# A change to a kernel

A Trainium2 kernel in Tile for eight cores. Each change is traced through the code before it is run; then its result is given, and at the end why.

## The inputs

From the reference program:

~~~python
D_MODEL = 1024
BATCH = 1
SEQ = 2048
DEPTH = 1
CHUNK = 64
D_MIX = D_MODEL
HEAD_DIM = 64
N_HEADS_A = 8
N_HEADS_B = 8
D_A = N_HEADS_A * HEAD_DIM
D_B = N_HEADS_B * HEAD_DIM
SG_BLOCK = 128
Q_BLOCK = 128
D_FF = 2816
CONV_W = 3
EPS = 1e-6
D_IN = 2 * D_A + 3 * D_B + N_HEADS_B
kernel_name = "hymba_gmlp_fox_convffn"
_drawn_inputs = setup_float32
def setup_float32(seed: int = 0) -> dict:
    key = jax.random.key(0)
    ks = jax.random.split(key, 14)
    L = DEPTH
    nrm = jax.random.normal
    return {
        "x": nrm(ks[0], (BATCH, SEQ, D_MODEL), jnp.float32),
        "norm_mix_g": 1.0 + 0.02 * nrm(ks[1], (L, D_MODEL), jnp.float32),
        "w_in": nrm(ks[2], (L, D_MODEL, D_IN), jnp.float32) * D_MODEL ** -0.5,
        "f_bias": 3.0 + 0.5 * nrm(ks[3], (L, N_HEADS_B), jnp.float32),
        "sg_ln_g": 1.0 + 0.02 * nrm(ks[4], (L, N_HEADS_A, HEAD_DIM), jnp.float32),
        "sg_w": nrm(ks[5], (L, N_HEADS_A, SG_BLOCK, SG_BLOCK), jnp.float32) * SG_BLOCK ** -0.5,
        "sg_b": 1.0 + 0.1 * nrm(ks[6], (L, N_HEADS_A, SG_BLOCK), jnp.float32),
        "w_out": nrm(ks[7], (L, D_MIX, D_MODEL), jnp.float32) * D_MIX ** -0.5,
        "norm_ffn_g": 1.0 + 0.02 * nrm(ks[8], (L, D_MODEL), jnp.float32),
        "w_up": nrm(ks[9], (L, D_MODEL, 2 * D_FF), jnp.float32) * D_MODEL ** -0.5,
        "w_conv": nrm(ks[10], (L, CONV_W, 2 * D_FF), jnp.float32) * CONV_W ** -0.5,
        "b_conv": 0.02 * nrm(ks[11], (L, 2 * D_FF), jnp.float32),
        "w_down": nrm(ks[12], (L, D_FF, D_MODEL), jnp.float32) * D_FF ** -0.5,
        "norm_final_g": 1.0 + 0.02 * nrm(ks[13], (D_MODEL,), jnp.float32),
    }
def setup_float32(seed=0):
    import zlib
    import numpy as np
    out = dict(_drawn_inputs(seed))
    spreads = {}
    factors = {'norm_mix_g': 3.347,
     'sg_ln_g': 7.966,
     'norm_ffn_g': 12.255,
     'b_conv': 24.799,
     'norm_final_g': 20.645,
     'sg_b': 2.865}
    for name, (base, spread) in spreads.items():
        noise = np.random.default_rng([zlib.crc32(name.encode()), seed]).standard_normal(out[name].shape)
        drawn = base * np.exp(spread * noise) if base else spread * noise
        out[name] = __import__('jax').numpy.asarray(drawn.astype(out[name].dtype))
    for name, factor in factors.items():
        out[name] = (out[name] * factor).astype(out[name].dtype)
    return out
def setup_inputs():
    return {k: jnp.asarray(v).astype(jnp.bfloat16) for k, v in setup_float32(0).items()}
~~~

## The kernel

This version passes the check below. Parts that the changes do not touch are left out, as marked.

~~~python
import numpy as np
import concourse.bass as bass
from concourse import mybir
from concourse.kernels.custom_comms.operand import get_peer_info
from concourse.libnrt import PhysicalAddress, logical_to_physical_core_id
BF = mybir.dt.bfloat16
F32 = mybir.dt.float32
AF = mybir.ActivationFunctionType
ALU = mybir.AluOpType
AX = mybir.AxisListType
NEG = -1.0e30
# ... lines 12 to 18 stand in the diff
    ET = mybir.EngineType
    with tc.manual_schedule(engines={ET.PE, ET.Activation, ET.DVE, ET.SP}):
        _kernel(tc, ins, outs)
def _kernel(tc, ins, outs):
    nc = tc.nc
    out = outs[0]
    V, S, P, T = nc.vector, nc.scalar, nc.gpsimd, nc.tensor
    SYNC = mybir.DependencyInfo(mybir.DependencyClass.Sync, mybir.DependencyReason.DATA)
    def gate(dma, on):
        tc.add_manual_dep(dma.ins, on.ins.name, SYNC, reason="pace the weight loads")
    cpool_cm = tc.sbuf_pool(name="const", bufs=1)
    cpool = cpool_cm.__enter__()
    big_cm = tc.sbuf_pool(name="big", bufs=1)
    big = big_cm.__enter__()
    WO, LATE, X2 = 45056, 45056 + 16384, 45056 + 16384 + 24576
    xs = cpool.tile([128, 2, 1024], BF, name="xs")
    ident = cpool.tile([128, 128], BF, name="ident")
    mask_ts = cpool.tile([128, 128], BF, name="mask_ts")
    mask_st = cpool.tile([128, 128], BF, name="mask_st")
    w_out = big.tile([128, 8, 1024], BF, name="w_out", offset=WO)
    o_last = big.tile([128, 4, 7, 256], BF, name="o_last", offset=WO)
    w_up = [cpool.tile([128, 8, 2, 256], BF, name=f"w_up{c}") for c in range(8)]
    w_up += [big.tile([128, 8, 2, 256], BF, name=f"w_up{c}", offset=LATE + 8192 * (c - 8)) for c in range(8, 11)]
    x2 = big.tile([128, 2, 1024], F32, name="x2", offset=X2)
    prm_a = cpool.tile([128, 24], F32, name="prm_a")
    prm_b = cpool.tile([128, 88], F32, name="prm_b")
    prm_c = cpool.tile([128, 88], F32, name="prm_c")
# ... lines 46 to 52 stand in the diff
    w_qk = [big.tile([128, 8, 512], BF, name=f"w_qk{w}", offset=8320 + 8192 * w) for w in range(2)]
    w_ua = [big.tile([128, 8, 512], BF, name=f"w_ua{w}", offset=8320 + 16384 + 8192 * w) for w in range(2)]
    PT = [big.tile([128, n * 512], BF, name=f"PT{n}", offset=o) for n, o in ((8, 0), (7, 8192), (6, 15360), (5, 21504))]
    w_dn = [big.tile([128, 2, 1024], BF, name=f"w_dn{c}", offset=4096 * c) for c in range(11)]
    r8 = lambda ap: ap.rearrange("(k p) -> k p", p=128)
    prm_in_a = cpool.tile([24, 128], BF, name="prm_in_a")
    fb = cpool.tile([128, 8], BF, name="fb")
    nc.scalar.dma_start(out=prm_in_a[0:8, :], in_=r8(ins["norm_mix_g"][0]))
    nc.scalar.dma_start(out=fb[:], in_=ins["f_bias"][0].partition_broadcast(128))
    for m in range(2):
        nc.sync.dma_start(out=xs[:, m, :], in_=ins["x"][0, m * 128:(m + 1) * 128, :])
    w_in = ins["w_in"][0].rearrange("(k p) c -> p k c", p=128)
    nc.sync.dma_start(out=w_vf[:], in_=w_in[:, :, 2048:2568])
    for w in range(2):
# ... lines 67 to 79 stand in the diff
        ones = sp.tile([128, 128], F32, name="ones")
        negtri = sp.tile([128, 128], F32, name="negtri")
        negone = sp.tile([128, 128], F32, name="negone")
        lng = big.tile([128, 512], BF, name="lng", offset=LATE + 20544)
        sgw = big.tile([128, 8, 128], BF, name="sgw", offset=LATE + 21568)
        S.preload_act_table_set("natural_log_exp_and_others")
# ... lines 86 to 89 left out
        V.memset(eps[:], EPS)
# ... lines 91 to 94 left out
        P.dma_start(out=sel[:], in_=nc.inline_tensor(sel_np, name="sel_tab")[:, :])
        P.affine_select(out=ident[:], in_=ones[:], pattern=[[-1, 128]], compare_op=ALU.is_equal, fill=0.0, base=0,
                        channel_multiplier=1)
        P.affine_select(out=negtri[:], in_=negone[:], pattern=[[1, 128]], compare_op=ALU.is_ge, fill=0.0, base=0,
                        channel_multiplier=-1)
        wps0 = ps_t("warm_ps")
        def warm_up(n):
            for _ in range(n):
                T.matmul(wps0[:, 0:512], lhsT=warm[:, 0:128], rhs=warm[:], start=True, stop=True)
# ... lines 104 to 109 left out
        qT = big.tile([128, 2048], BF, name="qT", offset=LATE)
        kT = big.tile([128, 2048], BF, name="kT", offset=LATE + 4096)
        vr = big.tile([128, 16, 65], BF, name="vr", offset=LATE + 8192)
        q_snd = big.tile([64, 8, 256], BF, name="q_snd", offset=LATE + 10272)
        k_snd = big.tile([64, 8, 256], BF, name="k_snd", offset=LATE + 14368)
        c_snd = sp.tile([24, 256], BF, name="c_snd")
        v_snd = big.tile([128, 8, 2, 65], BF, name="v_snd", offset=LATE + 18464)
        pair = lambda x: float(np.array([x * 0x10001], np.uint32).view(np.float32)[0])
        one2, mone2 = pair(0x3F80), pair(0xBF80)
        P.memset(kT[64:128, :].bitcast(F32), 0.0)
        P.memset(qT[64:128, :].bitcast(F32), 0.0)
        P.memset(qT[64:70, :].bitcast(F32), one2)
        P.memset(kT[96:98, :].bitcast(F32), mone2)
        P.memset(v_snd[:, :, :, 64:65], 1.0)
        zeros = sp.tile([128, 128], BF, name="zeros")
        V.memset(zeros[:], 0.0)
        V.memset(mhalf[:], -0.5)
        V.memset(halo_r[:, 0, :], 0.0)
        P.affine_select(out=mask_ts[:], in_=zeros[:], pattern=[[-1, 128]], compare_op=ALU.is_ge, fill=NEG, base=0,
                        channel_multiplier=1)
        P.affine_select(out=mask_st[:], in_=zeros[:], pattern=[[1, 128]], compare_op=ALU.is_ge, fill=NEG, base=0,
                        channel_multiplier=-1)
        P.dma_start(out=sgw[:], in_=ins["sg_w"][0].rearrange("h t s -> t h s"))
        P.dma_start(out=prm_in_a[8:16, :], in_=r8(ins["norm_ffn_g"][0]))
        P.dma_start(out=prm_in_a[16:24, :], in_=ins["sg_b"][0])
        junk = sp.tile([128, 1024], BF, name="junk")
        ss = sp.tile([128, 2], F32, name="ss")
        rs = sp.tile([128, 2], F32, name="rs")
        xn = sp.tile([128, 2, 1024], BF, name="xn")
        hT = sp.tile([128, 8, 256], BF, name="hT")
        tpa = ps_1("tpa", BF)
        T.transpose(tpa[:, 0:8], prm_in_a[0:8, :], ident[0:8, 0:8])
        S.activation(out=junk[:], in_=xs[:, 0, :], func=AF.Square, accum_out=ss[:, 0:1])
        V.tensor_tensor_reduce(out=xn[:, 1, :], in0=xs[:, 1, :], in1=xs[:, 1, :], scale=1.0, scalar=0.0, op0=ALU.mult,
                               op1=ALU.add, accum_out=ss[:, 1:2])
        S.activation(out=rs[:], in_=ss[:], func=AF.Ln, bias=eps[:], scale=1.0 / 1024)
        S.activation(out=rs[:], in_=rs[:], func=AF.Exp, scale=-0.5)
        warm_up(2)
        tps = []
        for m in range(2):
            V.tensor_scalar(out=xn[:, m, :], in0=xs[:, m, :], scalar1=rs[:, m:m + 1], scalar2=None, op0=ALU.mult)
            tp = ps_2("tpx", BF)
            tps.append(tp)
            for k in range(8):
                T.transpose(tp[:, k * 128:(k + 1) * 128], xn[:, m, k * 128:(k + 1) * 128], ident[:])
        warm_up(4)
        V.tensor_copy(out=prm_a[:, 0:8], in_=tpa[:, 0:8])
        for hh in range(2):
            V.tensor_tensor(
                out=hT[:, 4 * hh:4 * hh + 4, 0:128],
                in0=tps[0][:, 512 * hh:512 * hh + 512].rearrange("p (k t) -> p k t", k=4),
                in1=prm_a[:, 4 * hh:4 * hh + 4].unsqueeze(2).to_broadcast([128, 4, 128]),
                op=ALU.mult,
            )
        for k in range(8):
            S.activation(out=hT[:, k, 128:256], in_=tps[1][:, k * 128:(k + 1) * 128], func=AF.Copy, scale=prm_a[:, k:k + 1])
# ... lines 166 to 168 left out
        fps = ps_1("fps")
        vps = ps_2("vps")
        for m in range(2):
            for k in range(8):
                T.matmul(vps[:, m * 512:(m + 1) * 512], lhsT=hT[:, k, m * 128:(m + 1) * 128], rhs=w_vf[:, k, 0:512],
                         start=(k == 0), stop=(k == 7))
            for k in range(8):
                T.matmul(fps[:, m * 8:m * 8 + 8], lhsT=hT[:, k, m * 128:(m + 1) * 128], rhs=w_vf[:, k, 512:520],
                         start=(k == 0), stop=(k == 7))
        V.tensor_tensor(out=fa[:], in0=fps[:, 0:16].rearrange("p (m h) -> p m h", m=2),
                        in1=fb[:].unsqueeze(1).to_broadcast([128, 2, 8]), op=ALU.add)
        S.activation(out=fe[:], in_=fa[:], func=AF.Abs)
        S.activation(out=fe[:], in_=fe[:], func=AF.Exp, scale=-1.0)
        S.activation(out=fe[:], in_=fe[:], func=AF.Ln, bias=1.0)
        V.scalar_tensor_tensor(out=ls[:], in0=fa[:], scalar=0.0, in1=fe[:], op0=ALU.min, op1=ALU.subtract)
# ... lines 184 to 206 left out
        for w, snd in ((0, q_snd), (1, k_snd)):
            scl = 0.125 if w == 0 else 1.0
            for cp in range(2):
                ps = ps_1("qkps")
# ... lines 211 to 215 left out
                for e in range(2):
                    src = ps[64 * e:64 * e + 64, :].rearrange("p (c t) -> p c t", c=2)
                    dst = snd[:, 4 * e + 2 * cp:4 * e + 2 * cp + 2, :]
# ... lines 219 to 224 left out
        with tc.collective(replica_groups=GROUPS, shared_outs=[qT[0:64, :], kT[0:64, :], kT[67:70, :], vr[:]], sems=3) as cc:
            s_c, s_qk, s_v = cc.sems
            n_c = cc.remote_dma_broadcast_einops(
                kT[67:70, :].rearrange("p (r t) -> p r t", r=8), c_snd[:], remote_sem=s_c, rearrange="R (S a) t -> S a R t")
            nv = cc.remote_dma_broadcast_einops(
                vr[:].rearrange("p (r m) d -> p r (m d)", r=8), v_snd[:].rearrange("p s m d -> p s (m d)"),
                remote_sem=s_v, rearrange="R p S f -> S p R f")
            n = cc.remote_dma_broadcast_einops(
                qT[0:64, :].rearrange("p (r t) -> p r t", r=8), q_snd[:], remote_sem=s_qk, rearrange="R p S f -> S p R f")
            n += cc.remote_dma_broadcast_einops(
                kT[0:64, :].rearrange("p (r t) -> p r t", r=8), k_snd[:], remote_sem=s_qk, rearrange="R p S f -> S p R f")
# ... lines 236 to 245 left out
        def ua(half, dst, m, k0=0, k1=8):
            if k0 == 0:
                ua_ps[half, m] = ps_2("uaps")
            ps = ua_ps[half, m]
# ... lines 250 to 258 left out
        pre = sp.tile([128, 8], F32, name="pre")
# ... lines 260 to 265 left out
        P.memset(pre[:], 0.0)
        P.memset(selr[64:70, :], 1.0)
        P.memset(selr[64:67, :], 0.0)
        def offsets():
            V.tensor_copy(out=tot[64:70, :], in_=kT[64:70, :].rearrange("p (r t) -> p r t", r=8)[:, :, 255])
            V.tensor_tensor_scan(out=pre[64:70, 1:8], data0=ones[64:70, 0:7], data1=tot[64:70, 0:7], initial=0.0,
                                 op0=ALU.mult, op1=ALU.add)
            ops = ps_1("ops")
            T.matmul(ops[:, 0:8], lhsT=selr[64:70, :], rhs=pre[64:70, :], start=True, stop=True)
            r3 = slice(64, 67)
            V.tensor_copy(out=oh[r3, :], in_=ops[r3, 0:8])
            V.scalar_tensor_tensor(out=o1[r3, :], in0=oh[r3, :], scalar=sel[r3, 0:1], in1=ops[r3, 0:8], op0=ALU.mult, op1=ALU.add)
            V.tensor_copy(out=om[r3, :], in_=o1[r3, :])
            for e in range(2):
                V.scalar_tensor_tensor(out=ol2[r3, :, e], in0=om[r3, :], scalar=sel[r3, 1:2], in1=o1[r3, :],
                                       op0=ALU.mult, op1=ALU.add)
            V.tensor_copy(out=kT[r3, :].bitcast(F32).rearrange("p (r t) -> p r t", r=8),
                          in_=ol2[r3].rearrange("p r e -> p (r e)").bitcast(F32).unsqueeze(2).to_broadcast([3, 8, 128]))
        def sg_mu(m):
            V.tensor_reduce(out=mu[:, 8 * m:8 * m + 8], in_=hv(va)[:, 8 * m:8 * m + 8, :], axis=AX.X, op=ALU.add)
# ... lines 286 to 289 left out
        def sg_cen():
            sg_mu(1)
            V.tensor_scalar(out=mu[:], in0=mu[:], scalar1=1.0 / 64, scalar2=None, op0=ALU.mult)
            P.tensor_tensor(out=hv(cen), in0=hv(va), in1=mu[:].unsqueeze(2).to_broadcast([128, 16, 64]), op=ALU.subtract)
        def sg_sq():
            S.activation(out=va[:], in_=cen[:], func=AF.Square)
        def sg_gain(x):
            m, c = x // 2, slice(256 * (x % 2), 256 * (x % 2) + 256)
            P.tensor_tensor(out=cen[:, m, c], in0=cen[:, m, c], in1=lng[:, c], op=ALU.mult)
        def sg_var():
            V.tensor_reduce(out=var[:], in_=hv(va), axis=AX.X, op=ALU.add)
        def sg_vn():
            S.activation(out=var[:], in_=var[:], func=AF.Ln, bias=eps[:], scale=1.0 / 64)
            S.activation(out=var[:], in_=var[:], func=AF.Exp, scale=-0.5)
        def sg_vn2():
            V.tensor_tensor(out=hv(vn), in0=hv(cen), in1=var[:].unsqueeze(2).to_broadcast([128, 16, 64]), op=ALU.mult)
        def sg_wT():
            tpw = ps_1("tpw", BF)
            for h in range(8):
                T.transpose(tpw[:, h * 128:(h + 1) * 128], sgw[:, h, :], ident[:])
            V.tensor_copy(out=wT[:].rearrange("p h t -> p (h t)"), in_=tpw[:])
            P.memset(wT[64:128, :, 0:64], 0.0)
        def conv_prm():
            tpb = ps_1("tpb", BF)
            T.transpose(tpb[:, 0:88], prm_in_b[:], ident[0:88, 0:88])
            T.transpose(tpb[:, 128:216], prm_in_c[:], ident[0:88, 0:88])
            T.transpose(tpb[:, 256:280], prm_in_a[:], ident[0:24, 0:24])
            V.tensor_copy(out=prm_a[:, 8:24], in_=tpb[:, 264:280])
# ... lines 318 to 320 left out
        reduces = []
        pm_of, ov_of, rec_of, p2_of = {}, {}, {}, {}
        def p1_chunk(g, i, b0, b1):
            if g not in pm_of:
                pm_of[g] = sp.tile([128, 2, 4], F32, name="pm", tag="pm", bufs=3)
            ps = ps_1("p1")
            n = (b1 - b0) * 128
            diag = b1 == i + 1
            T.matmul(ps[:, 0:n], lhsT=qT[:, i * 128:(i + 1) * 128], rhs=kT[:, b0 * 128:b1 * 128], start=True, stop=not diag)
            if diag:
                T.matmul(ps[:, n - 128:n], lhsT=ident[:], rhs=mask_ts[:], start=False, stop=True)
            r = V.tensor_reduce(out=pm_of[g][:, i % 2, b0 // 4:b0 // 4 + 1], in_=ps[:, 0:n], axis=AX.X, op=ALU.max)
            reduces.append((n, r))
        def p1_max(g):
            nc_ = g // 2 + 1
            nm = sp.tile([128, 2], F32, name="nm", tag="nm", bufs=2)
            V.tensor_reduce(out=nm[:], in_=pm_of[g][:, :, 0:nc_], axis=AX.X, op=ALU.max)
            P.tensor_copy(out=nm3[:, 2 * g:2 * g + 2, 0], in_=nm[:])
            P.tensor_tensor(out=nm3[:, 2 * g:2 * g + 2, 1], in0=nm[:], in1=nm3[:, 2 * g:2 * g + 2, 0], op=ALU.subtract)
        def rowmax(g):
            tr = sp.tile([128, 2, 32], BF, name="tr", tag="tr", bufs=2)
            V.transpose(out=tr[:], in_=nm3[:, 2 * g:2 * g + 2, :])
            rows = qT[96:98, g * 256:(g + 1) * 256].rearrange("p (i q r) -> p i q r", i=2, q=4)
            for q in range(4):
                P.tensor_copy(out=rows[:, :, q, :], in_=tr[32 * q:32 * q + 2, :, :])
        def p2_half(g, c, h):
            if h == 0:
                p2_of[g, c] = ps_2("p2")
            ps = p2_of[g, c]
# ... lines 350 to 352 left out
            for b in range(4 * c + 2 * h, 4 * c + 2 * h + 2):
                diag = b >= 2 * g
                w = 128 if b == 2 * g + 1 else 256
                T.matmul(ps[:, n:n + w], lhsT=kT[:, b * 128:(b + 1) * 128], rhs=qT[:, q0 + 256 - w:q0 + 256],
                         start=True, stop=not diag)
                if diag:
                    T.matmul(ps[:, n:n + 128], lhsT=ident[:], rhs=mask_st[:], start=False, stop=True)
                n += w
            if h == 1 or 4 * c + 2 == 2 * g + 2:
# ... lines 362 to 371 stand in the diff
                o0 = b * 256 + (il * 128 if b < 2 * g + 1 else 0)
                T.matmul(ov[:, il * 65:il * 65 + 65], lhsT=pt[:, o0:o0 + 128], rhs=vr[:, b, :], start=(b == 0), stop=(b == i))
        def pv_rec(g):
            rec_of[g] = sp.tile([128, 2], F32, name="rec", tag="rec", bufs=2)
            V.reciprocal(out=rec_of[g][:], in_=ov_of[g][:, 0:130].rearrange("p (i d) -> p i d", i=2)[:, :, 64])
        def pv_norm(g):
            if g > 3:
                for il in range(2):
                    S.activation(out=o_snd[:, 2 * g + il, :], in_=ov_of[g][:, il * 65:il * 65 + 64], func=AF.Copy,
                                 scale=rec_of[g][:, il:il + 1])
            else:
                V.tensor_tensor(out=o_snd[:, 2 * g:2 * g + 2, :],
                                in0=ov_of[g][:, 0:130].rearrange("p (i d) -> p i d", i=2)[:, :, 0:64],
                                in1=rec_of[g][:].unsqueeze(2).to_broadcast([128, 2, 64]), op=ALU.mult)
        def attention(extra):
            p1 = [(g, i, b0, min(b0 + 4, i + 1)) for g in range(7, -1, -1) for i in (2 * g, 2 * g + 1) for b0 in range(0, i + 1, 4)]
            p2 = [(g, c, h) for g in range(7, -1, -1) for c in range((2 * g + 5) // 4) for h in range(2) if 4 * c + 2 * h < 2 * g + 2]
            pv = [(g, il, b0, min(b0 + 4, 2 * g + il + 1)) for g in range(7, -1, -1) for il in range(2)
                  for b0 in range(0, 2 * g + il + 1, 4)]
            pe = dve = act = pool = 0.0
            a_free, b_free = [0.0, 0.0, 0.0], [0.0, 0.0]
            ready_q, ready_p, normed, ov_at, later = {}, {}, {8: 0.0}, {}, []
# ... lines 394 to 399 stand in the diff
                    cand.append((min(a_free) + hop, 1))
                if p2:
                    g, c, h = p2[0]
                    if h:
                        t = 0.0
                    elif g in ready_q and (g > 3 or not left(pv, g + 4)):
                        t = max(ready_q[g], min(b_free) + hop)
                    else:
                        t = INF
# ... lines 409 to 416 stand in the diff
                        t = max(ready_p[g], normed[g + 1]) if g in ready_p and g + 1 in normed else INF
                    cand.append((t, 2))
                now = [k for t, k in cand if t <= pe]
                if now:
                    k = min(now)
                else:
                    t, k = min(cand + [(x[0], 9) for x in later])
                    assert t < INF
                    pe = max(pe, t)
# ... lines 426 to 431 stand in the diff
                    g, i, b0, b1 = p1.pop(0)
                    n = (b1 - b0) * 128
                    pe += n * 0.52 + (66 if b1 == i + 1 else 0)
                    x = a_free.index(min(a_free))
                    dve = max(dve, pe + hop) + 67 + 1.042 * n
                    a_free[x] = dve
                    p1_chunk(g, i, b0, b1)
                    lf = left(p1, g)
                    if not lf:
                        p1_max(g)
                        dve += 210
# ... lines 443 to 448 stand in the diff
                            nonlocal dve
                            rowmax(g)
                            dve = max(dve, t) + 140
                            ready_q[g] = dve + 950
                            if g == 0:
                                dve += 1200
                                extra["vn"]()
                                for x in range(3):
                                    later.append((dve + 300 + 1200 * x, lambda t, x=x: mix(t, x)))
                        later.append((dve + 550, move))
                    if (g, lf) in extra:
                        tp, tv = extra[g, lf]()
                        pe += tp
                        dve += tv
                elif k == 3:
                    g, c, h = p2.pop(0)
                    if h == 0:
                        bx = b_free.index(min(b_free))
# ... lines 467 to 469 left out
                    if n:
                        act = max(act, pe + hop) + 52 + n / 1.2
                        b_free[bx] = act
                    if not left(p2, g):
# ... lines 474 to 481 stand in the diff
                    if not left(pv, g):
                        def rec(t, g=g):
                            nonlocal dve
                            pv_rec(g)
                            dve = max(dve, t) + 77
                            later.append((dve + hop, lambda t, g=g: norm(t, g)))
                        def norm(t, g):
                            nonlocal act, dve
                            pv_norm(g)
                            if g > 3:
                                act = max(act, t) + 400
# ... lines 493 to 506 stand in the diff
                T.matmul(mx[:, h * 128:(h + 1) * 128], lhsT=wT[:, 4 * hh + h, :],
                         rhs=vn[:, :, 64 * (4 * hh + h):64 * (4 * hh + h) + 64], start=True, stop=True)
            for h4 in range(4):
                h = 4 * hh + h4
                V.scalar_tensor_tensor(
                    out=outa[:, :, 64 * h:64 * h + 64], in0=mx[:, h4 * 128:(h4 + 1) * 128].rearrange("p (m d) -> p m d", m=2),
                    scalar=prm_a[:, 16 + h:17 + h], in1=u[:, :, 64 * h:64 * h + 64], op0=ALU.add, op1=ALU.mult)
        def sg_out():
            tp = ps_1("tpo", BF)
            for m in range(2):
# ... lines 517 to 524 stand in the diff
        def u_part(x):
            ua(0, u, x // 4, 2 * (x % 4), 2 * (x % 4) + 2)
            if x == 7:
                S.preload_act_table_set("natural_log_exp_and_others")
        extra = {(7, 7 - x): lambda x=x: ex(lambda: u_part(x), 530, 0) for x in range(8)}
        extra[7, 6] = lambda: (sg_cen(), ex(lambda: u_part(1), 530, 700))[1]
        extra[7, 1] = lambda: (sg_sq(), ex(lambda: u_part(6), 530, 0))[1]
        for x, at in enumerate(((6, 6), (6, 2), (5, 4), (5, 0))):
            extra[at] = lambda x=x: ex(lambda: sg_gain(x), 0, 0)
        extra[5, 2] = lambda: ex(sg_wT, 530, 600)
        extra[4, 2] = lambda: ex(conv_prm, 150, 400)
        extra[3, 2] = lambda: ex(sg_var, 0, 1200)
        extra[2, 1] = lambda: ex(sg_vn, 0, 0)
        extra["vn"] = sg_vn2
# ... lines 539 to 546 stand in the diff
        early = [(w_out[:, 2 * h:2 * h + 2, :], wo[:, 2 * h:2 * h + 2, :]) for h in range(2)]
        wb = ins["w_out"][0, 512:1024, :].rearrange("(j s e d) c -> e s d j c", s=2, e=2, d=64)
        early += [(w_out[64 * s2:64 * s2 + 64, 4 + 2 * e:6 + 2 * e, :], wb[e, s2]) for e in range(2) for s2 in range(2)]
        ups = [[(w_up[c][:, :, a, :], up_g[:, :, a, 256 * c:256 * c + 256]) for a in range(2)] for c in range(11)]
        n_early = 5
        for c in range(n_early):
            early += ups[c]
        total = sum(cst for cst, _ in reduces)
        acc, marks = 0, []
        for cst, r in reduces:
            marks.append((acc / total, r))
            acc += cst
        for li, (dst, src) in enumerate(early):
            d = nc.sync.dma_start(out=dst, in_=src)
            gate(d, [r for f, r in marks if f <= 0.85 * li / len(early)][-1])
        o_rcv = sp.tile([128, 2, 8, 64], BF, name="o_rcv")
        with tc.collective(replica_groups=GROUPS, shared_outs=[o_rcv[:]], sems=1) as cc:
            (s_o,) = cc.sems
# ... lines 565 to 610 stand in the diff
            cc.wait_inc(s_h, n, acquire=[halo_r[:]])
        dns = [(w_dn[c][:], dn[:, 2 * c:2 * c + 2, :]) for c in range(11)]
        nc.sync.dma_start(out=gfin[:], in_=ins["norm_final_g"][:].partition_broadcast(128))
        late = dns[0:4]
        for c in range(n_early, 11):
            late += ups[c] + ([dns[c - 1]] if c - 1 >= 4 else [])
        late.append(dns[10])
        for li, (dst, src) in enumerate(late):
            d = nc.sync.dma_start(out=dst, in_=src)
            if li == 0:
                gate(d, arrive)
    pid = nc.vector.partition_id()
    pid_sp = nc.sync.partition_id()
    def to_first(cc, pieces):
        for arm in tc.SwitchCoreId([mybir.EngineType.Pool]):
# ... lines 626 to 628 left out
            if rank:
                info = get_peer_info(arm.pa, core(0))
                for sem, dst, src in pieces:
                    cc.remote_dma(dst[:, rank - 1, :], src, remote_sem=sem, pid=info.peer_pid,
                                  routing_id=info.peer_routing_id, dma_engine_mask=info.peer_dma_mask)
            else:
                total = sum(bin(get_peer_info(core(r), core(0)).peer_dma_mask).count("1") for r in range(1, 8))
# ... lines 636 to 651 stand in the diff
                V.scalar_tensor_tensor(out=y[:], in0=ps[:, 1:129], scalar=prm_b[:, 44 + c:45 + c], in1=y[:],
                                       op0=ALU.mult, op1=ALU.add)
                z = fp.tile([128, 128], BF if a else F32, name=f"z{a}", tag=f"z{a}", bufs=3)
                V.scalar_tensor_tensor(out=z[:], in0=ps[:, 0:128], scalar=prm_b[:, c:c + 1], in1=y[:], op0=ALU.mult, op1=ALU.add)
                zs.append(z)
            return zs
# ... lines 658 to 669 stand in the diff
            xg = fp.tile([128, 1024], F32, name="xg", tag="xg", bufs=1)
            jk = fp.tile([128, 1024], BF, name="jk", tag="jk", bufs=1)
            sf = fp.tile([128, 4], F32, name="sf", tag="sf", bufs=2)
            sm = fp.tile([128, 1], F32, name="sm", tag="sm", bufs=2)
            y = fp.tile([128, 1024], BF, name="yo", tag="yo", bufs=2)
            last = m == 0
            n = 2 if last else 4
# ... lines 677 to 683 stand in the diff
                P.tensor_tensor(out=xg[:, q(i)], in0=x3[:, q(i)], in1=gfin[:, q(i)], op=ALU.mult)
            def bias(i):
                P.tensor_scalar(out=sf[:, i:i + 1], in0=sf[:, i:i + 1], scalar1=EPS, scalar2=None, op0=ALU.add)
            def scale():
                for i in range(1, n):
                    P.tensor_tensor(out=sf[:, 0:1], in0=sf[:, 0:1], in1=sf[:, i:i + 1], op=ALU.add)
                P.tensor_tensor(out=sm[:], in0=sf[:, 0:1], in1=mhalf[:, 0:1], op=ALU.pow)
            def mul(i):
                if not last:
                    P.tensor_scalar(out=y[:, q(i)], in0=xg[:, q(i)], scalar1=sm[:, 0:1], scalar2=None, op0=ALU.mult)
                elif i < 2:
                    S.activation(out=y[:, q(i)], in_=xg[:, q(i)], func=AF.Copy, scale=sm[:, 0:1])
                else:
                    V.scalar_tensor_tensor(out=y[:, q(i)], in0=x3[:, q(i)], scalar=sm[:, 0:1], in1=gfin[:, q(i)],
                                           op0=ALU.mult, op1=ALU.mult)
# ... lines 699 to 710 left out
                        nc.sync.dma_start(out=o3[:, 0, :], in_=y[:])
                        nc.sync.dma_start(out=o3[:, 1:8, :], in_=o_first[:])
            f = lambda g, *i: lambda: [g(x) for x in i]
            if last:
                return [f(add, 0), f(square, 0), f(gain, 0, 1), f(bias, 0), f(add, 1), f(square, 1), scale, f(mul, 0, 2, 1, 3), send]
# ... lines 716 to 743 stand in the diff
~~~

## The check

Each version is built for the chip and then run in the instruction-level simulator with its race detector on. The run must end, and the outputs must be finite and agree with the reference within bounds. A version can fail by a data race, a semaphore race, a deadlock, NaN or inf, wrong values, a read of memory that it has not written, or a refusal by the build. The simulator fills memory that was never written with NaN and refuses most reads of bytes that still belong to an earlier tile. Tile gives a tile its slot at its first write; tiles of one tag take their slots in the order in which the code first writes them, while other ready work may be reordered; a deadlock over slots is found when the kernel is built. The race detector takes semaphore waits and drains, with what follows from them, as order. Queue order serves between TensorE's matmuls and transposes, except in the row-tile case below; on another engine it does not order a compute instruction's write after an earlier compute instruction's read, whatever the distance. It also counts as data races, when nothing orders them, two engines on one PSUM bank and 32-partition quadrant, reads included; two matmuls from different row tiles of one tiling mode into one bank and quadrant; and two Pool instructions in which different Q7 cores both read or both write the same 16 partitions, the cores being counted from each operand's start partition. A wait on an engine's compute instruction covers its earlier compute instructions. Most reads of SBUF or PSUM bytes last written under another tensor's name are refused, padding included.

## Change 1, to the kernel above

~~~diff
--- before.py
+++ after.py
@@ -12,7 +12,6 @@
 EPS = 1e-6
 GROUPS = [list(range(8))]
 NJ = 22
-LAG = 6
 def input_shard_spec():
     return {"x": (None, ("core_a", "core_b", "hbm"), None)}
 def kernel(tc, ins, outs):
@@ -46,7 +45,7 @@
     gfin = cpool.tile([128, 1024], BF, name="gfin")
     eps = cpool.tile([128, 1], F32, name="eps")
     mhalf = cpool.tile([128, 1], F32, name="mhalf")
-    h2T = cpool.tile([128, 8, 258], BF, name="h2T")
+    hm = [[cpool.tile([128, 4, 130], BF, name=f"hm{m}{h}") for h in range(2)] for m in range(2)]
     halo_s = cpool.tile([128, 16], BF, name="halo_s")
     halo_r = cpool.tile([128, 9, 16], BF, name="halo_r")
     w_vf = big.tile([128, 8, 520], BF, name="w_vf", offset=0)
@@ -67,13 +66,21 @@
         nc.sync.dma_start(out=w_qk[w][:], in_=w_in[:, :, 1024 + 512 * w:1536 + 512 * w])
     for w in (1, 0):
         nc.sync.dma_start(out=w_ua[w][:], in_=w_in[:, :, 512 * w:512 * w + 512])
-    with tc.sbuf_pool(name="st1", bufs=1) as sp, tc.psum_pool(name="psA", bufs=1) as pp:
+    pp_cm = tc.psum_pool(name="ps", bufs=1)
+    pp = pp_cm.__enter__()
+    turn = {"n": 0, "A": 0, "B": 0}
+    def bank(b, name, dt=F32, n=1):
+        turn["n"] += 1
+        return pp.tile([128, (512 if dt == F32 else 1024) * n], dt, name=f"{name}_{turn['n']}", offset=2048 * b)
+    with tc.sbuf_pool(name="st1", bufs=1) as sp:
         def ps_1(name, dt=F32):
-            return pp.tile([128, 512 if dt == F32 else 1024], dt, name=name, tag="A", bufs=3)
+            turn["A"] += 1
+            return bank((turn["A"] - 1) % 3, name, dt)
         def ps_2(name, dt=F32):
-            return pp.tile([128, 1024 if dt == F32 else 2048], dt, name=name, tag="B", bufs=2)
+            turn["B"] += 1
+            return bank(3 + 2 * ((turn["B"] - 1) % 2), name, dt, 2)
         def ps_t(name, dt=F32):
-            return pp.tile([128, 512 if dt == F32 else 1024], dt, name=name, tag="T", bufs=1)
+            return bank(7, name, dt)
         prm_in_b = sp.tile([88, 128], BF, name="prm_in_b")
         prm_in_c = sp.tile([88, 128], BF, name="prm_in_c")
         sel = sp.tile([128, 2], F32, name="sel")
@@ -362,10 +369,11 @@
                 S.activation(out=pt[:, c * 1024:c * 1024 + n], in_=ps[:, 0:n], func=AF.Exp)
                 return n
             return 0
+        in_t = lambda g: g > 3 or g == 1
         def pv_part(g, il, b0, b1):
             pt = PT[(7 - g) % 4]
             if g not in ov_of:
-                ov_of[g] = ps_t("ov") if g > 3 else ps_1("ov")
+                ov_of[g] = ps_t("ov") if in_t(g) else ps_1("ov") if g else bank(2, "ov")
             ov = ov_of[g]
             i = 2 * g + il
             for b in range(b0, b1):
@@ -394,6 +402,8 @@
             left = lambda lst, g: sum(1 for x in lst if x[0] == g)
             hop = 110
             INF = 1e12
+            mixed = []
+            done_pre = False
             while p1 or p2 or pv:
                 cand = []
                 if p1:
@@ -409,8 +419,12 @@
                     cand.append((t, 3))
                 if pv:
                     g = pv[0][0]
-                    if g <= 3 and g not in ov_at and (p1 or g not in ready_p):
+                    if g not in ready_p or (not in_t(g) and g not in ov_at and p1):
                         t = INF
+                    elif g == 1:
+                        t = max(ready_p[g], normed[4])
+                    elif g == 0:
+                        t = max(ready_p[g], a_free[2] + hop if g not in ov_at else 0.0)
                     elif g <= 3:
                         t = max(ready_p[g], min(a_free) + hop if g not in ov_at else 0.0)
                     else:
@@ -426,6 +440,11 @@
                 for it in sorted([x for x in later if x[0] <= pe], key=lambda x: x[0]):
                     later.remove(it)
                     it[1](it[0])
+                if not done_pre and not p1 and not p2 and len(mixed) == 3 and (2 in ov_at or not left(pv, 2)):
+                    done_pre = True
+                    extra["pre"]()
+                    pe += 2640
+                    continue
                 if k == 9:
                     continue
                 if k == 1:
@@ -443,6 +462,7 @@
                         def mix(t, x):
                             nonlocal pe, dve
                             extra["mix", x]()
+                            mixed.append(x)
                             pe = max(pe, t) + (270 if x < 2 else 540)
                             dve = max(dve, pe + hop) + (1100 if x < 2 else 700)
                         def move(t, g=g):
@@ -474,8 +494,8 @@
                         ready_p[g] = act + hop
                 else:
                     g, il, b0, b1 = pv.pop(0)
-                    if g <= 3 and g not in ov_at:
-                        ov_at[g] = a_free.index(min(a_free))
+                    if not in_t(g) and g not in ov_at:
+                        ov_at[g] = a_free.index(min(a_free)) if g else 2
                         a_free[ov_at[g]] = INF
                     pv_part(g, il, b0, b1)
                     pe += (b1 - b0) * 34
@@ -493,14 +513,29 @@
                                 normed[g] = act + hop
                             else:
                                 dve = max(dve, t) + 210
-                                a_free[ov_at[g]] = dve
+                                if g != 1:
+                                    a_free[ov_at[g]] = dve
                         later.append((pe + hop, rec))
             while later:
                 it = min(later, key=lambda x: x[0])
                 later.remove(it)
                 it[1](it[0])
+            if not done_pre:
+                extra["pre"]()
         outa = sp.tile([128, 2, 512], BF, name="outa")
-        mixT = sp.tile([128, 8, 256], BF, name="mixT")
+        mix_s = sp.tile([128, 2, 4, 128], BF, name="mix_s")
+        mix_o = [sp.tile([128, 4, 128], BF, name=f"mix_o{m}") for m in range(2)]
+        wps = {}
+        def proj(m, nn, k0, k1):
+            c = slice(nn * 512, nn * 512 + 512)
+            for k in range(k0, k1):
+                T.matmul(wps[m, nn][:], lhsT=mix_s[:, m, k, :] if k < 4 else mix_o[m][:, k - 4, :], rhs=w_out[:, k, c],
+                         start=False, stop=(k == 7))
+        def pre(m):
+            for nn in range(2):
+                wps[m, nn] = bank((3, 0)[m] + nn, "wps")
+                T.matmul(wps[m, nn][:], lhsT=ident[:], rhs=xs[:, m, nn * 512:nn * 512 + 512], start=True, stop=False)
+                proj(m, nn, 0, 4)
         def sg_mix(hh):
             mx = ps_1("mx")
             for h in range(4):
@@ -517,8 +552,7 @@
                 for k in range(4):
                     T.transpose(tp[:, m * 512 + k * 128:m * 512 + (k + 1) * 128], outa[:, m, k * 128:(k + 1) * 128], ident[:])
             for m in range(2):
-                V.tensor_copy(out=mixT[:, 0:4, m * 128:(m + 1) * 128],
-                              in_=tp[:, m * 512:m * 512 + 512].rearrange("p (k t) -> p k t", k=4))
+                V.tensor_copy(out=mix_s[:, m].rearrange("p k t -> p (k t)"), in_=tp[:, m * 512:m * 512 + 512])
         def ex(f, pe_cost, dve_cost):
             f()
             return pe_cost, dve_cost
@@ -539,8 +573,9 @@
         extra["mix", 0] = lambda: sg_mix(0)
         extra["mix", 1] = lambda: sg_mix(1)
         extra["mix", 2] = lambda: sg_out()
+        extra["pre"] = lambda: pre(1)
         attention(extra)
-        sg_out()
+        S.preload_act_table_set("silu_and_others")
         up_g = ins["w_up"][0].rearrange("(k p) (a c) -> p k a c", p=128, a=2)
         dn = ins["w_down"][0].rearrange("(j p) c -> p j c", p=128)
         wo = ins["w_out"][0].rearrange("(k p) c -> p k c", p=128)
@@ -565,46 +600,51 @@
             n = cc.remote_dma_broadcast_einops(
                 o_rcv[:], o_snd[:].rearrange("p (s m) d -> p s m d", s=8), remote_sem=s_o, rearrange="R p S m d -> S p m R d")
             cc.wait_inc(s_o, n, acquire=[o_rcv[:]])
-        ss2 = sp.tile([128, 2, 2], F32, name="ss2")
-        rs2 = sp.tile([128, 2], F32, name="rs2")
-        wps = [ps_2("wo") for _ in range(2)]
-        def proj(m, k0, k1):
+        ss2 = [[sp.tile([128, 1], F32, name=f"ss2{m}{h}") for h in range(2)] for m in range(2)]
+        rs2 = [sp.tile([128, 1], F32, name=f"rs2{m}") for m in range(2)]
+        xm = [[sp.tile([128, 512], BF, name=f"xm{m}{h}") for h in range(2)] for m in range(2)]
+        tph = {}
+        def square(m, nn):
+            S.activation(out=junk[:, 0:512], in_=wps[m, nn][:], func=AF.Square, scale=1.0 / 32, accum_out=ss2[m][nn][:])
+            if nn == 0:
+                P.tensor_scalar(out=ss2[m][0][:], in0=ss2[m][0][:], scalar1=EPS, scalar2=None, op0=ALU.add)
+            else:
+                P.tensor_tensor(out=ss2[m][0][:], in0=ss2[m][0][:], in1=ss2[m][1][:], op=ALU.add)
+                P.tensor_tensor(out=rs2[m][:], in0=ss2[m][0][:], in1=mhalf[:, 0:1], op=ALU.pow)
+        def normed(m):
+            V.tensor_scalar(out=xm[m][0][:], in0=wps[m, 0][:], scalar1=rs2[m][:, 0:1], scalar2=None, op0=ALU.mult)
+            S.activation(out=xm[m][1][:], in_=wps[m, 1][:], func=AF.Copy, scale=rs2[m][:, 0:1])
+        def flip(m):
+            for h in range(2):
+                tph[m, h] = bank(((5, 6), (2, 7))[m][h], "tph", BF)
+                for k in range(4):
+                    T.transpose(tph[m, h][:, k * 128:(k + 1) * 128], xm[m][h][:, k * 128:(k + 1) * 128], ident[:])
+        def gained(m):
+            V.tensor_tensor(out=hm[m][0][:, :, 2:130], in0=tph[m, 0][:, 0:512].rearrange("p (k t) -> p k t", k=4),
+                            in1=prm_a[:, 8:12].unsqueeze(2).to_broadcast([128, 4, 128]), op=ALU.mult)
+            for k in range(4):
+                S.activation(out=hm[m][1][:, k, 2:130], in_=tph[m, 1][:, k * 128:(k + 1) * 128], func=AF.Copy,
+                             scale=prm_a[:, 12 + k:13 + k])
+        pre(0)
+        tpo = [bank((6, 5)[m], "tpo2", BF) for m in range(2)]
+        for m in (1, 0):
+            for k in range(4):
+                T.transpose(tpo[m][:, k * 128:(k + 1) * 128], o_rcv[:, m, 2 * k:2 * k + 2, :].rearrange("p r d -> p (r d)"), ident[:])
+        arrive = V.tensor_copy(out=mix_o[1][:].rearrange("p k t -> p (k t)"), in_=tpo[1][:, 0:512])
+        S.copy(out=mix_o[0][:].rearrange("p k t -> p (k t)"), in_=tpo[0][:, 0:512])
+        for m in (1, 0):
             for nn in range(2):
-                for k in range(k0, k1):
-                    T.matmul(wps[m][:, nn * 512:(nn + 1) * 512], lhsT=mixT[:, k, m * 128:(m + 1) * 128],
-                             rhs=w_out[:, k, nn * 512:(nn + 1) * 512], start=(k == 0), stop=(k == 7))
-        for m in range(2):
-            proj(m, 0, 4)
-        tp = ps_1("tpo2", BF)
-        for m in range(2):
-            for k in range(4):
-                T.transpose(tp[:, m * 512 + k * 128:m * 512 + (k + 1) * 128],
-                            o_rcv[:, m, 2 * k:2 * k + 2, :].rearrange("p r d -> p (r d)"), ident[:])
-            arrive = V.tensor_copy(out=mixT[:, 4:8, m * 128:(m + 1) * 128],
-                                   in_=tp[:, m * 512:m * 512 + 512].rearrange("p (k t) -> p k t", k=4))
-        for m in range(2):
-            proj(m, 4, 8)
-            for nn in range(2):
-                c = slice(nn * 512, nn * 512 + 512)
-                V.tensor_tensor(out=x2[:, m, c], in0=wps[m][:, c], in1=xs[:, m, c], op=ALU.add)
-                S.activation(out=junk[:, c], in_=x2[:, m, c], func=AF.Square, accum_out=ss2[:, m, nn:nn + 1])
-            V.tensor_tensor(out=rs2[:, m:m + 1], in0=ss2[:, m, 0:1], in1=ss2[:, m, 1:2], op=ALU.add)
-            S.activation(out=rs2[:, m:m + 1], in_=rs2[:, m:m + 1], func=AF.Ln, bias=eps[:], scale=1.0 / 1024)
-            S.activation(out=rs2[:, m:m + 1], in_=rs2[:, m:m + 1], func=AF.Exp, scale=-0.5)
-        S.preload_act_table_set("silu_and_others")
-        for m in range(2):
-            V.tensor_scalar(out=xn[:, m, :], in0=x2[:, m, :], scalar1=rs2[:, m:m + 1], scalar2=None, op0=ALU.mult)
-            tp = ps_1("tph", BF)
-            for k in range(8):
-                T.transpose(tp[:, k * 128:(k + 1) * 128], xn[:, m, k * 128:(k + 1) * 128], ident[:])
-            for hh in range(2):
-                V.tensor_tensor(
-                    out=h2T[:, 4 * hh:4 * hh + 4, 2 + m * 128:2 + (m + 1) * 128],
-                    in0=tp[:, 512 * hh:512 * hh + 512].rearrange("p (k t) -> p k t", k=4),
-                    in1=prm_a[:, 8 + 4 * hh:12 + 4 * hh].unsqueeze(2).to_broadcast([128, 4, 128]),
-                    op=ALU.mult,
-                )
-        P.tensor_copy(out=halo_s[:].rearrange("p (k t) -> p k t", k=8), in_=h2T[:, :, 256:258])
+                proj(m, nn, 4, 8)
+        square(1, 0)
+        square(1, 1)
+        square(0, 0)
+        normed(1)
+        flip(1)
+        square(0, 1)
+        gained(1)
+        normed(0)
+        for h in range(2):
+            P.tensor_copy(out=halo_s[:, 8 * h:8 * h + 8].rearrange("p (k t) -> p k t", k=4), in_=hm[1][h][:, :, 128:130])
         with tc.collective(replica_groups=GROUPS, shared_outs=[halo_r[:]], sems=1) as cc:
             (s_h,) = cc.sems
             n = cc.remote_dma_broadcast_einops(halo_r[:, 1:9, :], halo_s[:], remote_sem=s_h, repeat="R p f -> S p R f")
@@ -636,16 +676,29 @@
                 cc.wait_entry_barrier(synchronizes=[dst for _, dst, _ in pieces])
                 for sem, dst, _ in pieces:
                     cc.wait_inc(sem, total, acquire=[dst])
-    with tc.sbuf_pool(name="ffn", bufs=1, reuse_waits="tile") as fp, tc.psum_pool(name="psB", bufs=1, reuse_waits="tile") as pp:
-        accs = [pp.tile([128, 1024], F32, name=f"acc{m}") for m in range(2)]
+    with tc.sbuf_pool(name="ffn", bufs=1, reuse_waits="tile") as fp:
+        accs = {}
+        ups_n = [0]
         acts = {}
-        def up(m, j):
+        def up_mm(ps, m, j, a, c0, c1):
+            for k in range(8):
+                T.matmul(ps[:, c0:c1], lhsT=w_up[j // 2][:, k, a, (j % 2) * 128:(j % 2) * 128 + 128],
+                         rhs=hm[m][k // 4][:, k % 4, c0:c1], start=(k == 0), stop=(k == 7))
+        def up(m, j, between=None):
             zs = []
+            pss = []
             for a in range(2):
-                ps = pp.tile([128, 512], F32, name="up", tag="up", bufs=4)
-                for k in range(8):
-                    T.matmul(ps[:, 0:130], lhsT=w_up[j // 2][:, k, a, (j % 2) * 128:(j % 2) * 128 + 128],
-                             rhs=h2T[:, k, m * 128:m * 128 + 130], start=(k == 0), stop=(k == 7))
+                ps = bank((2, 7, 5, 6)[ups_n[0] % 4], "up")
+                ups_n[0] += 1
+                pss.append(ps)
+                for lo in ([0] if between is None else [2]):
+                    up_mm(ps, m, j, a, lo, 130)
+            if between is not None:
+                between()
+                for a in range(2):
+                    up_mm(pss[a], m, j, a, 0, 2)
+            for a in range(2):
+                ps = pss[a]
                 c = a * NJ + j
                 y = fp.tile([128, 128], F32, name=f"y{a}", tag=f"y{a}", bufs=3)
                 S.activation(out=y[:], in_=ps[:, 2:130], func=AF.Identity, bias=prm_c[:, 44 + c:45 + c], scale=prm_c[:, c:c + 1])
@@ -658,12 +711,14 @@
         def gate_up(m, j, zs):
             sg = fp.tile([128, 128], BF, name="sg", tag="sg", bufs=3)
             S.activation(out=sg[:], in_=zs[0][:], func=AF.Silu)
-            at = fp.tile([128, 128], BF, name="at", tag="at", bufs=LAG + 2)
+            at = fp.tile([128, 128], BF, name="at", tag="at", bufs=9)
             P.tensor_tensor(out=at[:], in0=sg[:], in1=zs[1][:], op=ALU.mult)
             acts[m, j] = at
         def down(m, j):
             for nn in range(2):
-                T.matmul(accs[m][:, nn * 512:(nn + 1) * 512], lhsT=acts[m, j][:], rhs=w_dn[j // 2][:, j % 2, nn * 512:(nn + 1) * 512],
+                if j == 0:
+                    accs[m, nn] = bank((3, 0)[m] + nn, "acc")
+                T.matmul(accs[m, nn][:], lhsT=acts[m, j][:], rhs=w_dn[j // 2][:, j % 2, nn * 512:(nn + 1) * 512],
                          start=(j == 0), stop=(j == NJ - 1))
         def finish(m):
             x3 = fp.tile([128, 1024], F32, name="x3", tag="x3", bufs=1)
@@ -677,7 +732,7 @@
             w = 1024 // n
             q = lambda i, w=256: slice(i * w, i * w + w)
             def add(i):
-                V.tensor_tensor(out=x3[:, q(i, w)], in0=accs[m][:, q(i, w)], in1=x2[:, m, q(i, w)], op=ALU.add)
+                V.tensor_tensor(out=x3[:, q(i, w)], in0=accs[m, i * w // 512][:, i * w % 512:i * w % 512 + w], in1=x2[:, m, q(i, w)], op=ALU.add)
             def square(i):
                 S.activation(out=jk[:, q(i, w)], in_=x3[:, q(i, w)], func=AF.Square, scale=1.0 / 32, accum_out=sf[:, i:i + 1])
             def gain(i):
@@ -716,28 +771,43 @@
             pcs = [f(add, 0)] + [lambda i=i: (add(i), square(i - 1), gain(i - 1)) for i in range(1, 4)]
             return pcs + [lambda: (square(3), gain(3), bias(0)), scale] + [f(mul, i) for i in range(4)] + [send]
         def halo():
-            V.tensor_copy(out=h2T[:, :, 0:2],
-                          in_=halo_r[:].rearrange("p r f -> p (r f)")[:, bass.ds(pid * 16, 16)].rearrange("p (k t) -> p k t", k=8))
+            for h in range(2):
+                V.tensor_copy(out=hm[0][h][:, :, 0:2],
+                              in_=halo_r[:, :, 8 * h:8 * h + 8].rearrange("p r f -> p r f")[:, bass.ds(pid, 1), :].rearrange("p r (k t) -> p (r k) t", k=4))
+        def first_half():
+            flip(0)
+            gained(0)
+            V.tensor_copy(out=hm[1][0][:, :, 0:2], in_=hm[0][0][:, :, 128:130])
+            S.copy(out=hm[1][1][:, :, 0:2], in_=hm[0][1][:, :, 128:130])
+        def keep(m, nn):
+            S.copy(out=x2[:, m, nn * 512:nn * 512 + 512], in_=wps[m, nn][:])
         o_first = fp.tile([128, 7, 1024], BF, name="o_first")
         fcc_cm = tc.collective(replica_groups=GROUPS, shared_outs=[o_last[:], o_first[:]], sems=5)
         fcc = fcc_cm.__enter__()
         steps = [(m, j) for m in (1, 0) for j in range(NJ)]
-        pend = []
+        pend, done = [], False
+        nd = 0
         for x, (m, j) in enumerate(steps):
             if x == NJ - 6:
                 halo()
-            zs = up(m, j)
-            if x >= LAG:
-                down(*steps[x - LAG])
+            zs = up(m, j, None if x else first_half)
+            while nd <= x - 2 - x // 10:
+                down(*steps[nd])
+                nd += 1
             gate_up(m, j, zs)
-            if x == NJ + LAG:
+            if x < 4:
+                keep((1, 1, 0, 0)[x], x % 2)
+            if nd >= NJ and not done:
+                done = True
                 pend = finish(1)
             if pend:
                 pend.pop(0)()
-        for x in range(LAG, 0, -1):
-            down(*steps[-x])
+        while nd < len(steps):
+            down(*steps[nd])
+            nd += 1
         for f in finish(0):
             f()
         fcc_cm.__exit__(None, None, None)
+    pp_cm.__exit__(None, None, None)
     big_cm.__exit__(None, None, None)
     cpool_cm.__exit__(None, None, None)
~~~

### Trace

1. Hunks in order.
   - `LAG` is removed.
   - `h2T` [128,8,258] becomes four `hm[m][h]` tiles [128,4,130].
   - Pool `psA` becomes one pool `ps` for the whole kernel. `bank(b, ...)` gives a fresh tile at offset 2048*b. `ps_1` rotates over banks 0-2, `ps_2` over 3-4 and 5-6, and `ps_t` is bank 7.
   - `in_t` moves the g=1 `ov` tile to bank 7 and g=0 to bank 2.
   - `attention` gains `mixed`, `done_pre`, a call of `extra["pre"]` in the loop and a fallback call at its end.
   - `mixT` splits into `mix_s` and `mix_o`. `proj` and `pre` are defined before `attention(extra)`.
   - One `sg_out()` after attention goes, and the Silu preload moves up.
   - The residual becomes an identity matmul; the second norm uses `wps`, Pool `pow`, and transposes in banks 5, 6, 2, 7.
   - `up` takes the four banks (2,7,5,6); `accs` take banks 3, 4, 0, 1.
   - `finish` reads per-bank accumulators. `halo`, `first_half`, `keep` and the `nd` loop are new or rewritten.

2. PSUM space. Eight banks of 2048 bytes are used: `ps_1` 0-2, `ps_2` 3-6, `ps_t` 7. `ps_2` asks for 1024 fp32 = 4096 bytes at bank 3 or 5, ending at bank 4 or 6. A bf16 tile of 1024 elements is 2048 bytes. Nothing runs past bank 7.

3. The strict rotation of `ps_1`. Can a later tile land on a bank whose `ov` still has matmuls to come on the same TensorE queue? `ov` of g=3 holds a bank for 7+8=15 matmuls, about 510 ns in the model, while the mixes are spaced by 1200. The exact banks depend on tiles made in lines 184 to 206 and others, which are left out, so the phase modulo 3 cannot be formed. Left undecided.

4. `pre(1)`: which operands does it read? `wps[m, nn] = bank((3, 0)[m] + nn, "wps")` puts m=1 in banks 0 and 1. The first matmul reads `ident` and `xs[:, 1, ...]`, both written early. It has `start=True`, covering the whole 512-column bank, and the rest use `start=False`, so `has_written` is set and the sum adds up. Then `proj(m, nn, 0, 4)` runs with k = 0..3.
   - `lhsT=mix_s[:, 1, k, :]`: written by `sg_out`, which is `extra["mix", 2]`. The loop call requires `len(mixed) == 3`, and the fallback stands after `while later`, so all mixes are traced by then. This operand is in order.
   - `rhs=w_out[:, k, c]`: the next step finds its writer.

5. Who writes `w_out`? The tile is declared `w_out = big.tile([128, 8, 1024], BF, name="w_out", offset=WO)`. Its loads are `early = [(w_out[:, 2 * h:2 * h + 2, :], wo[...]) for h in range(2)]`, giving k = 0..3, and `w_out[64 * s2:..., 4 + 2 * e:6 + 2 * e, :]`, giving k = 4..7. Together they fill all eight k. They are issued by `d = nc.sync.dma_start(out=dst, in_=src)`, in the loop over `early`.
   That loop stands after `attention(extra)`; even `wo` is defined after it. `marks` needs the finished `reduces` list, so the loop cannot come earlier.

6. Could the order of tracing be harmless, since the DMAs are gated on reduces in the middle of attention? Before the change the first use of `w_out` was `proj(m, 0, 4)`, after the DMA loop in the code, so the dependency was a read after a write. Now both paths to `pre(1)` lie inside `attention`: the `done_pre` branch, and `if not done_pre: extra["pre"]()` as its last lines. Dependencies are taken from the access history in code order. When the matmul is traced, nothing has written `w_out`, so it gets no wait on the load. The later DMA instead gets a write-after-read dependency on the matmul. `gate` adds a wait on a reduce to the DMA, never a wait of the matmul on the DMA.

7. Might those bytes hold anything under this name? `w_out` covers `big` offsets 45056 to 61439. `w_ua` ends at 8320+16384+16384 = 41088, PT at 21504+5120 = 26624, and `LATE` starts at 61440. `o_last` shares the offset but is written only in the last collective. A second load in a left-out line would duplicate the full load printed; the verdict takes the printed loads as the writers. The eight matmuls of `proj` inside `pre(1)` (four k times two nn) therefore read bytes nobody has written, which the simulator holds as NaN.

8. `pre(0)` comes after the DMA loop and after the o collective, so its reads of `w_out` are ordered. The fault belongs to m=1 alone.

9. Second norm. `square(m, nn)` scales by 1/32, so the sum of squares is divided by 1024; EPS is added once on half 0, and the pow exponent is -0.5. Pool reads only SBUF tiles, which suits the Trainium skill's rule that GpSimd has no path to PSUM.

10. Halo indexing. `halo_s[:, 8h + 2k + t]` matches the old (k t) order. `halo_r[:, :, 8h:8h+8]` sliced with `bass.ds(pid, 1)` has an r of size 1, so (r k) gives four rows of two. `hm[0]` columns 0:2 are written at x = 16, before m=0 starts at x = 22. `hm[1]` columns 0:2 come from `first_half`, whose call precedes the `up_mm(..., 0, 2)` matmuls. Order and shapes agree.

11. The `nd` loop. At x=3, `x - 2 - x // 10` is 1, so step 0 goes down; at x=22 the bound is 18, at x=43 it is 37. Before the gate of step 43, 37 steps are down, leaving steps 37 to 43, seven `at` tiles within nine. `accs` of m=1 take banks 0 and 1 at x=3, after the code of `keep` for m=1 (x=0,1). For m=0, `keep` is at x=2,3 and step 22 goes down much later. These close.

12. Weighing. The read of `w_out` in `pre(1)` precedes its only printed loads on every path, so it does not depend on timing. The `ps_1` rotation is merely open. The unwritten read should be met first; if it is not stopped at the read, NaN would spread through `wps[1, 0]` and `wps[1, 1]` into the outputs. The forecast is a failure by a read of memory never written.

Verdict before the run: it reads memory that it has not written, or goes out of bounds (chance of passing: 4 in 100).

### Result

The version read memory that it had not written, or went out of bounds.

~~~text
concourse.bass_interp.WorkerFailure: Worker process crashed during simulation: 1 (exit code 1), 2 (exit code 1), 3 (exit code 1), 4 (exit code 1), 5 (exit code 1), 6 (exit code 1), 7 (exit code 1), 8 (exit code 1)
Worker 1 raised RuntimeError: Attempt to read data for sbuf tensor w_out_106 (id: 10) accessed memory that's uninitialized
(The other workers' errors are in this exception's `raised`, and on stderr.)
~~~

## Trying a fix

Steps 5 to 7 hold: the tensor named w_out_106 is the w_out that the four k of proj read in pre(1), before its loads are traced. The loads must be traced before pre(1) yet after every reduce; the call of extra["pre"], where p1 is empty, gives both.

~~~diff
--- before.py
+++ after.py
@@ -574,7 +574,4 @@
         extra["mix", 1] = lambda: sg_mix(1)
         extra["mix", 2] = lambda: sg_out()
-        extra["pre"] = lambda: pre(1)
-        attention(extra)
-        S.preload_act_table_set("silu_and_others")
         up_g = ins["w_up"][0].rearrange("(k p) (a c) -> p k a c", p=128, a=2)
         dn = ins["w_down"][0].rearrange("(j p) c -> p j c", p=128)
@@ -587,12 +584,16 @@
         for c in range(n_early):
             early += ups[c]
-        total = sum(cst for cst, _ in reduces)
-        acc, marks = 0, []
-        for cst, r in reduces:
-            marks.append((acc / total, r))
-            acc += cst
-        for li, (dst, src) in enumerate(early):
-            d = nc.sync.dma_start(out=dst, in_=src)
-            gate(d, [r for f, r in marks if f <= 0.85 * li / len(early)][-1])
+        def load_early():
+            total = sum(cst for cst, _ in reduces)
+            acc, marks = 0, []
+            for cst, r in reduces:
+                marks.append((acc / total, r))
+                acc += cst
+            for li, (dst, src) in enumerate(early):
+                d = nc.sync.dma_start(out=dst, in_=src)
+                gate(d, [r for f, r in marks if f <= 0.85 * li / len(early)][-1])
+        extra["pre"] = lambda: (load_early(), pre(1))
+        attention(extra)
+        S.preload_act_table_set("silu_and_others")
         o_rcv = sp.tile([128, 2, 8, 64], BF, name="o_rcv")
         with tc.collective(replica_groups=GROUPS, shared_outs=[o_rcv[:]], sems=1) as cc:
~~~

The matmuls of pre(1) now wait for the loads, which are gated only on reduces traced earlier, so no cycle arises. The order of the DMAs and all sizes stay. The failing run had got past the build and into pre(1), which speaks against a deadlock over the ps_1 banks. A hidden second fault is possible: first_half reads xm[0] after the pool st1 has closed, when ffn tiles may share its bytes. That is the main doubt. Chance of passing: 68 in 100.

The patched version passed the check.

The run confirms the patch as a whole: with the loads traced first, the check passes; no chip ran the patched version. It cures the fault, because the matmuls of `pre(1)` now wait for the loads they read. That is the order their data need, and neither a gate nor a part of the change is given up. The doubt about `xm[0]` in `first_half` did not show in this check.

## Why change 1 failed

The deciding rule is that a read waits only for writes traced before it; it comes from the way Tile tracks accesses in code order. Before the change, `proj(m, 0, 4)` stood after the loop over `early`, and that place alone protected it.

On a chip the same order would multiply stale SBUF bytes into the residual of the second 128 tokens, so the outputs would be wrong (not run).

The trace in hindsight. The forecast was right, by the true cause. Steps 4 to 6 decided it.

Step 11 has the bounds right (1 at x=3, 18 at x=22, 37 at x=43) but miscounts with them: `while nd <= ...` includes the bound, so step 0 goes down at x=2 and x=3 takes step 1. Before the gate of step 43, 38 steps are down, which leaves steps 38 to 43, six `at` tiles under `bufs=9`. Its conclusions stand, since x=2 still comes after the `keep` calls for m=1. Step 5 is false where it says that the loop "cannot come earlier": `reduces` is complete once `p1` is empty, which both calls of `extra["pre"]` require, and the patched version runs the loop there. The statement under the fix that steps 5 to 7 hold goes too far on that one point. Neither slip touches the verdict.

Step 3 rested on left-out lines and stayed open; the patched version keeps that rotation unchanged and passes, which settles it for the check only.

To carry over. When a read is moved to run earlier in the code, for instance into a callback, find the lines that write each of its operands and check that they are traced before the read itself; they may stand inside the same callback, as they do in the patch.
